# A change to a kernel

A Trainium2 kernel in Tile. Each change is traced through the code before it is run; then its result is given, and at the end why.

## The inputs

From the reference program:

~~~python
D_MODEL = 2048
BATCH = 1
SEQ = 256
DEPTH = 2
N_A_LAYERS = DEPTH // 2
N_B_LAYERS = DEPTH - N_A_LAYERS
SSM_GROUP = 16
SSM_GROUPS = D_MODEL // SSM_GROUP
SSM_STATE = 64
SCAN_CHUNK = 128
HEAD_DIM = 128
N_HEADS = D_MODEL // HEAD_DIM
DILATION_CFG = ((128, 1), (512, 4), (2048, 16))
N_GROUPS = len(DILATION_CFG)
ATTN_BLOCK = 128
D_FF = -(-8 * D_MODEL // (3 * 256)) * 256
EPS = 1e-6
RET_HEADS = 6
RET_W = RET_HEADS * HEAD_DIM
RET_CHUNK = 128
DIFF_HEADS = 4
DIFF_QK = HEAD_DIM // 2
DIFF_W = DIFF_HEADS * HEAD_DIM
Q_BLOCK = 128
LRU_W = 768
LRU_BLOCKS = 8
LRU_BW = LRU_W // LRU_BLOCKS
CONV_W = 4
LRU_C = 8.0
D_MIX = RET_W + DIFF_W + LRU_W
SPLIT_SIZES = (RET_W, RET_W, RET_W, RET_W,
               DIFF_W, DIFF_W, DIFF_W, DIFF_W,
               LRU_W, LRU_W)
D_IN = sum(SPLIT_SIZES)
ROPE_THETA = 10000.0
_drawn_inputs = setup_inputs
def setup_inputs(seed=0):
    out = dict(first_inputs(seed))
    for name, value in second_inputs(seed + 1).items():
        if name != "x":
            out[name + "_2"] = value
    return out
def setup_inputs(seed=0):
    import zlib
    import numpy as np
    out = dict(_drawn_inputs(seed))
    spreads = {}
    factors = {'mix_norm': 2.716,
     'ssm_a_re': 200.0,
     'kv_norm': 3.837,
     'k_norm': 8.0,
     'q_norm': 8.0,
     'diff_lambda_k1_2': 3.469,
     'diff_subln_g_2': 15.852,
     'lru_ba_2': 200.0,
     'lru_bx_2': 64.0,
     'lru_conv_b_2': 8.0,
     'lru_wa_2': 2.698,
     'post_norm_g_2': 3.33}
    for name, (base, spread) in spreads.items():
        noise = np.random.default_rng([zlib.crc32(name.encode()), seed]).standard_normal(out[name].shape)
        drawn = base * np.exp(spread * noise) if base else spread * noise
        out[name] = jnp.asarray(drawn.astype(out[name].dtype))
    for name, factor in factors.items():
        out[name] = (out[name] * factor).astype(out[name].dtype)
    return out
~~~

## The kernel

This version passes the check below. Parts that the changes do not touch are left out, as marked.

~~~python
import math
from contextlib import ExitStack
import concourse.bass as bass
import concourse.tile as tile
from concourse import mybir
from concourse._compat import with_exitstack
from concourse.masks import make_identity
F32 = mybir.dt.float32
F32R = mybir.dt.float32r
BF16 = mybir.dt.bfloat16
I32 = mybir.dt.int32
AF = mybir.ActivationFunctionType
ALU = mybir.AluOpType
AX = mybir.AxisListType
PSUM = bass.MemoryType.PSUM
EPS = 1e-6
D = 2048
KT = D // 128
WB = (2, 4)
VD, WD = 1, 1
class Ctx:
    pass
def load_unit(k, W, r0, nk, c0, cw):
    nc = k.nc
    raw = k.wraw.tile([128, 4, 512], F32, name="wraw")
# ... lines 26 to 30 left out
    for a in range(0, nk, 2):
        n = min(2, nk - a)
        hi = k.whi.tile([128, 2, 512], F32R, name="whi")
        lo = k.wlo.tile([128, 2, 512], F32R, name="wlo")
        nc.scalar.copy(hi[:, :n, :cw], raw[:, a:a + n, :cw])
        nc.vector.tensor_tensor(
            lo[:, :n, :cw], raw[:, a:a + n, :cw], hi[:, :n, :cw].bitcast(F32), ALU.subtract
        )
        for j in range(n):
            parts.append((hi[:, j, :cw], lo[:, j, :cw]))
    return parts
def gemm(k, xT, groups, W, c0, cw, ps=None):
    nc = k.nc
    xh, xl = xT
    if ps is None:
        ps = [k.psg.tile([128, 512], F32, name="psg") for _ in range(2)]
# ... lines 47 to 60 left out
def kgroups(n=KT, row0=0, kt0=0):
    return [[(kt0 + j, row0 + j * 128) for j in range(i, min(i + 4, n))] for i in range(0, n, 4)]
def split_transposed(k, src, dst, kts, gain=None):
    nc = k.nc
    hi, lo = dst
    for i0 in range(0, len(kts), 2):
        pt = k.psm.tile([128, 2, 256], F32, name="psm")
        pair = kts[i0:i0 + 2]
        for i, kt in enumerate(pair):
            for t in range(2):
                nc.tensor.transpose(pt[:, i, t * 128:(t + 1) * 128], src(t, i0 + i), k.ident)
        n = len(pair)
        if gain is None:
            h, l = hi[:, pair[0]:pair[0] + n, :], lo[:, pair[0]:pair[0] + n, :]
            nc.scalar.copy(h, pt[:, :n, :])
            nc.vector.tensor_tensor(l, pt[:, :n, :], h.bitcast(F32), ALU.subtract)
        else:
            for i, kt in enumerate(pair):
                gcol = gain[:, kt:kt + 1]
                nc.scalar.activation(hi[:, kt, :], pt[:, i, :], AF.Copy, scale=gcol)
                nc.vector.scalar_tensor_tensor(
                    lo[:, kt, :], pt[:, i, :], gcol, hi[:, kt, :].bitcast(F32), ALU.mult, ALU.subtract
                )
def act_pair(k, slot):
    p = k.act[slot]
    return (p.tile([128, KT, 256], F32R, name=f"act{slot}_hi"), p.tile([128, KT, 256], F32R, name=f"act{slot}_lo"))
def load_gain(k, vec):
    g = k.small.tile([128, KT], F32, name="gain")
    k.nc.scalar.dma_start(g, vec.rearrange("(k p) -> p k", p=128))
    return g
def rstd_of(k, ss, n, cols):
    nc = k.nc
    r = k.small.tile([128, 16], F32, name="rstd")
    nc.scalar.activation(r[:, :cols], ss, AF.Sqrt, scale=1.0 / n, bias=k.eps)
    nc.vector.reciprocal(r[:, :cols], r[:, :cols])
    return r
def x_stats(k):
    nc = k.nc
    ss = k.small.tile([128, 2], F32, name="ss")
    for t in range(2):
        part = k.small.tile([128, 4], F32, name="sspart")
        for n in range(4):
            junk = k.small.tile([128, 512], BF16, name="junk")
            nc.scalar.activation(junk, k.x[:, t, n * 512:(n + 1) * 512], AF.Square, accum_out=part[:, n:n + 1])
        nc.vector.tensor_reduce(ss[:, t:t + 1], part, AX.X, ALU.add)
    return rstd_of(k, ss, D, 2)
def x_transposed(k, gain, slot):
    xT = act_pair(k, slot)
    split_transposed(k, lambda t, kt: k.x[:, t, kt * 128:(kt + 1) * 128], xT, list(range(KT)), gain)
    return xT
@with_exitstack
def ffn(ctx, k, layer):
    nc, I = k.nc, k.I
    work = ctx.enter_context(k.tc.tile_pool(name="ffnw", bufs=2))
# ... lines 115 to 120 left out
    for s0 in range(0, nch, 4):
        n = min(4, nch - s0)
        mid = act_pair(k, 0)
        for c in range(s0, s0 + n):
            pg = gemm(k, xT, kgroups(), wgu, c * 512, 512)
            sil = []
            for t in range(2):
                s = work.tile([128, 512], F32, name="sil")
                nc.scalar.activation(s, pg[t], AF.Silu, scale=rstd[:, t:t + 1])
                sil.append(s)
            pu = gemm(k, xT, kgroups(), wgu, dff + c * 512, 512)
            m = work.tile([128, 2, 512], F32, name="midt")
# ... lines 133 to 135 left out
        for nn in range(4):
            pd = gemm(k, mid, kgroups(4 * n, s0 * 512), wd, nn * 512, 512)
            for t in range(2):
                xs = k.x[:, t, nn * 512:(nn + 1) * 512]
                nc.vector.tensor_tensor(xs, xs, pd[t], ALU.add)
def exp_col(k, pool, x):
    nc = k.nc
    n = pool.tile([128, 1], F32, name="ec_n")
    p = pool.tile([128, 1], F32, name="ec_p")
    ni = pool.tile([128, 1], I32, name="ec_i")
    nc.vector.tensor_scalar(x, x, 88.0, -87.0, ALU.min, ALU.max)
    nc.vector.tensor_scalar(n, x, math.log2(math.e), MAGIC, ALU.mult, ALU.add)
    nc.vector.tensor_scalar(n, n, -MAGIC, None, ALU.add)
    for c in (0.693359375, -2.12194440e-4):
        nc.vector.scalar_tensor_tensor(x, n, -c, x, ALU.mult, ALU.add)
    nc.vector.memset(p, 1.0 / math.factorial(8))
    for m in range(7, -1, -1):
        nc.vector.tensor_scalar(p, p, x, 1.0 / math.factorial(m), ALU.mult, ALU.add)
    nc.vector.tensor_scalar(n, n, 127.0, 8388608.0, ALU.add, ALU.mult)
    nc.vector.tensor_copy(ni, n)
    nc.vector.tensor_tensor(p, p, ni.bitcast(F32), ALU.mult)
    return p
def s5(k):
    nc, tc, I = k.nc, k.tc, k.I
    top = ExitStack()
    sA = top.enter_context(tc.tile_pool(name="s5a", bufs=1, side="right"))
    low = ExitStack()
    sB = low.enter_context(tc.tile_pool(name="s5b", bufs=1, side="right"))
    dr = top.enter_context(tc.tile_pool(name="s5d", bufs=1, space=bass.MemoryType.DRAM))
    ident = k.ident
    def cmul(out, t, a, b, c, d, sign, eng=None):
        e = eng or nc.vector
        e.tensor_tensor(out, a, b, ALU.mult)
        e.tensor_tensor(t, c, d, ALU.mult)
        e.tensor_tensor(out, out, t, ALU.add if sign > 0 else ALU.subtract)
    ar, ai = (sB.tile([128, 64], F32, name=n) for n in ("ar", "ai"))
    dt = sB.tile([128, 1], F32, name="dt")
    gain = sB.tile([128, 16], F32, name="s5gain")
    dsk = sB.tile([128, 16], F32, name="s5d")
    braw = k.x[:, 0, :].rearrange("p (r q h) -> p r q h", r=2, h=16)
    craw = k.x[:, 1, :].rearrange("p (r h q) -> p r h q", r=2, h=16)
    xs = sA.tile([64, 4, D], F32, name="S")
    xr = I["x"][0].rearrange("(c j) f -> c j f", j=4)
    nc.sync.dma_start(dt, I["ssm_log_dt"][0].rearrange("(g o) -> g o", o=1))
    nc.sync.dma_start(ai, I["ssm_a_im"][0])
    nc.sync.dma_start(ar, I["ssm_a_re"][0])
    nc.sync.dma_start(gain, I["mix_norm"][0].rearrange("(g h) -> g h", h=16))
    for j in range(4):
        nc.sync.dma_start(xs[:, j, :], xr[:, j, :])
    for r, n in enumerate(("re", "im")):
        nc.sync.dma_start(braw[:, r], I["ssm_b_" + n][0])
    nc.sync.dma_start(dsk, I["ssm_d"][0].rearrange("(g h) -> g h", h=16))
    for r, n in enumerate(("re", "im")):
        nc.sync.dma_start(craw[:, r], I["ssm_c_" + n][0])
    for r in range(2):
        nc.gpsimd.tensor_tensor(
            braw[:, r], braw[:, r], gain.unsqueeze(1).to_broadcast([128, 64, 16]), ALU.mult
        )
    pad = sA.tile([128, 2, 64, 2, 64], F32, name="pad")
    nc.gpsimd.memset(pad[64:128, 0], 0.0)
    nc.gpsimd.memset(pad[0:64, 1], 0.0)
    dtv = exp_col(k, sB, dt)
    lr, th, sn, cs, em, nr, den, w0, tq, ang, cre = (
        sB.tile([128, 64], F32, name="p_" + n)
        for n in ("lr", "th", "sn", "cs", "em", "nr", "den", "w0", "tq", "ang", "cre")
    )
    mag, cim = th, ang
    nc.vector.tensor_scalar(ang, ai, dtv, None, ALU.mult)
    reduce_angle(k, sB, ang, 64, wide=False)
    nc.vector.tensor_scalar(w0, ang, 0.5, None, ALU.mult)
    sincos(k, sB, ang, 64, sn, cs)
    nc.scalar.activation(w0, w0, AF.Sin)
    nc.vector.tensor_scalar(lr, ar, -1e-4, None, ALU.min)
    nc.vector.tensor_scalar(th, lr, dtv, 0.5, ALU.mult, ALU.mult)
    nc.scalar.activation(th, th, AF.Tanh)
    nc.vector.tensor_scalar(em, th, -1.0, 1.0, ALU.mult, ALU.add)
    nc.vector.reciprocal(em, em)
    nc.vector.scalar_tensor_tensor(em, th, 2.0, em, ALU.mult, ALU.mult)
    pw = sB.tile([128, 4, 2, 64], F32, name="pw")
    nc.vector.tensor_scalar(mag, em, 1.0, None, ALU.add)
    nc.vector.tensor_tensor(pw[:, 3, 0], mag, cs, ALU.mult)
    nc.vector.tensor_tensor(pw[:, 3, 1], mag, sn, ALU.mult)
    t2 = sB.tile([128, 2, 64], F32, name="t2")
    for o, a, e in ((2, 3, 1), (0, 2, 2)):
        ar_, ai_ = pw[:, a:a + e, 0], pw[:, a:a + e, 1]
        br_, bi_ = (pw[:, a, r].unsqueeze(1).to_broadcast([128, e, 64]) for r in range(2))
        cmul(pw[:, o:o + e, 0], t2[:, :e], ar_, br_, ai_, bi_, -1)
        cmul(pw[:, o:o + e, 1], t2[:, :e], ar_, bi_, ai_, br_, 1)
    nc.vector.scalar_tensor_tensor(w0, w0, -2.0, w0, ALU.mult, ALU.mult)
    nc.vector.tensor_tensor(nr, em, cs, ALU.mult)
    nc.vector.tensor_tensor(nr, nr, w0, ALU.add)
    ni = pw[:, 3, 1]
    cmul(den, tq, lr, lr, ai, ai, 1)
    nc.vector.reciprocal(den, den)
    cmul(cre, tq, nr, lr, ni, ai, 1)
    cmul(cim, tq, ni, lr, nr, ai, -1)
    nc.vector.tensor_tensor(cre, cre, den, ALU.mult)
    nc.vector.tensor_tensor(cim, cim, den, ALU.mult)
    pc = sB.tile([128, 2, 4, 64], F32, name="pc")
    t4 = sB.tile([128, 4, 64], F32, name="t4")
    def b1(a):
        return a.unsqueeze(1).to_broadcast([128, 4, 64])
    cmul(pc[:, 0], t4, pw[:, :, 0], b1(cre), pw[:, :, 1], b1(cim), -1)
    cmul(pc[:, 1], t4, pw[:, :, 0], b1(cim), pw[:, :, 1], b1(cre), 1)
    ss = sA.tile([64, 4], F32, name="ss")
    xn = sA.tile([64, 64, 2, 4, 16], F32, name="M")
    flat = xn.rearrange("p a b c d -> p (a b c d)")
    for j in range(4):
        nc.scalar.activation(flat[:, j * D:(j + 1) * D], xs[:, j, :], AF.Square, accum_out=ss[:, j:j + 1])
    rs = sA.tile([64, 4], F32, name="rs")
    nc.scalar.activation(rs, ss, AF.Sqrt, scale=1.0 / D, bias=k.eps[:64])
    nc.vector.reciprocal(rs, rs)
    for j in range(4):
        o, i = xn[:, :, :, j, :], xs[:, j, :].rearrange("p (a g h) -> p g a h", a=2, h=16)
        if j < 2:
            nc.scalar.activation(o, i, AF.Copy, scale=rs[:, j:j + 1])
        else:
            nc.vector.tensor_scalar(o, i, rs[:, j:j + 1], None, ALU.mult)
    def scatter(pt, dst, dve):
        for gh in range(2):
            for half in range(2):
                o, i = dst(slice(64 * gh, 64 * gh + 64), gh, half), pt[64 * half:64 * half + 64, :, 64 * gh:64 * gh + 64]
                if 2 * gh + half < dve:
                    nc.vector.tensor_copy(o, i)
                else:
                    nc.scalar.copy(o, i)
    def turn(src, dst, dve=0):
        pt = k.psm.tile([128, 4, 128], F32, name="psm")
        for i in range(4):
            nc.tensor.transpose(pt[:, i, :], src(i), ident)
        scatter(pt, dst, dve)
    def into_pad(ri, a):
        return lambda rows, gh, half: pad[rows, gh, :, ri, a + half:a + 8:2].rearrange("p g i -> p i g")
    U = sA.tile([128, 64, 64], F32, name="U")
    for g0 in range(0, 64, 8):
        pt = k.psm.tile([128, 8, 64], F32, name="psm")
        for i in range(8):
            nc.tensor.transpose(pt[:, i, :], xn[:, g0 + i].rearrange("p a c d -> p (a c d)"), ident[:64, :64])
        nc.scalar.copy(U[:, g0:g0 + 8, :], pt)
    A1 = sA.tile([128, 2, 64], F32, name="A1")
    A2 = sA.tile([128, 2, 64], F32, name="A2")
    pt = k.psm.tile([128, 128], F32, name="psm")
    nc.tensor.transpose(pt, pw[:, 0].rearrange("p r q -> p (r q)"), ident)
    for gh in range(2):
        rows = slice(64 * gh, 64 * gh + 64)
        for r in range(2):
            nc.scalar.copy(A1[rows, r], pt[0:64, rows])
            nc.scalar.activation(A2[rows, r], pt[64:128, rows], AF.Copy, scale=1.0 if r else -1.0)
    vpool = sB.tile([128, 2, 16, 64], F32, name="bb")
    for ri in range(2):
        for p0 in range(0, 64, 16):
            if p0 == 48:
                eng = nc.gpsimd
                vb = vpool[:, ri].rearrange("p a (j h) -> p a j h", j=4)
                t0 = sB.tile([128, 16, 4, 16], F32, name="s5tp")
            else:
                eng = nc.vector
                vb = sB.tile([128, 16, 4, 16], F32, name="vb", bufs=2)
                t0 = sB.tile([128, 16, 4, 16], F32, name="s5t", bufs=2)
            def b4(r):
                return braw[:, r, p0:p0 + 16, :].unsqueeze(2).to_broadcast([128, 16, 4, 16])
            def l4(r):
                return pc[:, r, :, p0:p0 + 16].rearrange("p j q -> p q j").unsqueeze(3).to_broadcast([128, 16, 4, 16])
            if ri == 0:
                cmul(vb, t0, b4(0), l4(0), b4(1), l4(1), -1, eng)
            else:
                cmul(vb, t0, b4(0), l4(1), b4(1), l4(0), 1, eng)
            vf = vb.rearrange("p (a q) j h -> p a (q j h)", q=2)
            for i0 in (0, 4):
                turn(lambda i: vf[:, i0 + i, :], into_pad(ri, p0 + 2 * i0), VD)
    S = sA.tile([128, 64, 2, 64], F32, name="S")
    nc.gpsimd.memset(S[:, 0], 0.0)
    for ri in range(2):
        for g0 in range(0, 64, 16):
            ps = [k.psg.tile([128, 8, 64], F32, name="psg") for _ in range(2)]
            for gh in range(2):
                for i in range(16):
                    nc.tensor.matmul(
                        ps[i // 8][64 * gh:64 * gh + 64, i % 8, :], pad[:, gh, g0 + i, ri, :], U[:, g0 + i, :],
                        start=True, stop=True,
                    )
            for i in range(2):
                g = g0 + 8 * i
                nc.scalar.copy(S[:, 1:64, ri, g:g + 8], ps[i][:, :, 0:63].rearrange("p g c -> p c g"))
    def bch(a):
        return a.unsqueeze(1).to_broadcast([128, 16, 64])
    wst = sA.tile([128, 8, 16, 64], F32, name="M")
    nc.scalar.mul(craw[:, 1], craw[:, 1], -1.0)
    for ri in range(2):
        for l in range(4):
            if l == 0:
                wb = craw[:, ri]
            else:
                wb = wst[:, 2 * (l - 1) + ri]
                t0 = sB.tile([128, 16, 64], F32, name="s5t", bufs=2)
                cr, ci = bch(pw[:, 4 - l, 0]), bch(pw[:, 4 - l, 1])
                if ri == 0:
                    cmul(wb, t0, craw[:, 0], cr, craw[:, 1], ci, 1)
                else:
                    cmul(wb, t0, craw[:, 1], cr, craw[:, 0], ci, -1)
            wf = wb.rearrange("p (a b) q -> p a (b q)", b=2)
            for i0 in (0, 4):
                turn(lambda i: wf[:, i0 + i, :], into_pad(ri, l * 16 + 2 * i0), WD)
    bb = sB.tile([128, 2, 16, 64], F32, name="bb")
    bv = braw.rearrange("p r q h -> p r h q")
    bT = wst[:, 6:8].rearrange("p r h q -> p (r h q)").rearrange("p (r h q) -> p r h q", r=2, h=16)
    for ri in range(2):
        t0 = sB.tile([128, 16, 64], F32, name="s5tp")
        cmul(bb[:, ri], t0, bv[:, 0], bch(cim if ri else cre), bv[:, 1], bch(cre if ri else cim), 1 if ri else -1, nc.gpsimd)
        bf = bb[:, ri].rearrange("p (a b) q -> p a (b q)", b=2)
        for i0 in (0, 4):
            turn(
# ... lines 348 to 350 left out
    dT = sA.tile([128, 2, 2, 8], F32, name="dT")
    eye = sA.tile([128, 16], F32, name="eye")
    nc.vector.tensor_tensor(dsk, dsk, gain, ALU.mult)
    pt = k.psm.tile([16, 128], F32, name="psm")
    nc.tensor.transpose(pt, dsk, ident)
    nc.gpsimd.memset(dT, 0.0)
    nc.gpsimd.memset(eye, 0.0)
    pv = pt.rearrange("p (a b q i) -> p a b q i", a=2, b=2, q=4)
    for q in range(4):
        r = slice(32 * q, 32 * q + 16)
        nc.scalar.copy(dT[r], pv[:, :, :, q, :])
        nc.gpsimd.tensor_copy(eye[r], ident[r, r])
    low.close()
    k.act = [k.ctx.enter_context(tc.tile_pool(name="acta", bufs=1))]
    load_x(k)
    M = sA.tile([128, 2, 64, 64], F32, name="M")
    nc.gpsimd.memset(M[:, 0], 0.0)
    zb = sA.tile([128, 512], BF16, name="zb")
    nc.gpsimd.memset(zb, 0.0)
    def bank(ps, start):
        nc.tensor.matmul(ps.rearrange("p a b -> p (a b)"), zb[:, 0:128], zb, start=start, stop=not start)
    for half in range(2):
        for gh in range(2):
            ps = k.psm.tile([128, 8, 64], F32, name="psm")
            bank(ps, True)
            for i in range(8):
                for r in range(2):
                    for q in range(4):
                        g = half * 32 + q * 8 + i
                        nc.tensor.matmul(
                            ps[32 * q:32 * q + 16, i, :], bT[:, r, :, g], pad[:, gh, g, r, :], start=False, stop=False
                        )
            bank(ps, False)
            kd = sA.tile([128, 8, 64], F32, name="kd", bufs=2)
            nc.scalar.copy(kd, ps)
            dg = sA.tile([128, 8, 16], F32, name="dg", bufs=2)
            nc.gpsimd.tensor_tensor(
                dg, eye.unsqueeze(1).to_broadcast([128, 8, 16]),
                dT[:, gh, half].unsqueeze(2).to_broadcast([128, 8, 16]), ALU.mult,
            )
            nc.gpsimd.tensor_tensor(kd[:, :, 0:16], kd[:, :, 0:16], dg, ALU.add)
            kp = dr.tile([16, 32, 64], F32, name=f"kp{half}{gh}")
            for q in range(4):
# ... lines 394 to 397 left out
    for a in (0, 32):
        gs = slice(a, a + 32)
        for c in range(1, 63):
            G, N = S[:, c, :, gs], S[:, c + 1, :, gs]
            t1 = sA.tile([128, 2, 32], F32, name=f"sc1_{a}", bufs=2)
            t2 = sA.tile([128, 2, 32], F32, name=f"sc2_{a}", bufs=2)
# ... lines 404 to 410 left out
    def own(kb):
        pool, nm = (k.psg, "psg") if kb < 4 else (k.psm, "psm")
        ps = pool.tile([128, 8, 64], F32, name=nm)
        bank(ps, True)
        for gh in range(2):
            rows = slice(64 * gh, 64 * gh + 64)
            for i in range(8):
                g = kb * 8 + i
                nc.tensor.matmul(ps[rows, i, :], U[rows, g, :], M[rows, 0, g, :], start=False, stop=False)
        return ps
    ys = [own(kb) for kb in range(early)]
    def states(kbs):
        for gh in range(2):
            rows = slice(64 * gh, 64 * gh + 64)
            for kb in kbs:
                for i in range(8):
                    for r in range(2):
                        g = kb * 8 + i
                        nc.tensor.matmul(
                            ys[kb][rows, i, :], S[:, :, r, g], pad[:, gh, g, r, :], start=False, stop=False
                        )
        for kb in kbs:
            bank(ys[kb], False)
    for kb in range(8):
        if kb >= early:
            ys.append(own(kb))
        if kb % 2 == 0 and kb < early:
            states((kb, kb + 1))
# ... lines 439 to 446 left out
        pt = k.psm.tile([128, 4, 2, 64], F32, name="psm")
        for l in range(4):
            nc.tensor.transpose(pt[:, l].rearrange("p a c -> p (a c)"), yg[:, l, fs], ident)
        for gh in range(2):
            hi = gT[0][:, gh * 8 + kb, :].rearrange("p (c l) -> p l c", l=4)
            lo = gT[1][:, gh * 8 + kb, :].rearrange("p (c l) -> p l c", l=4)
            nc.scalar.copy(hi, pt[:, :, gh])
            nc.vector.tensor_tensor(lo, pt[:, :, gh], hi.bitcast(F32), ALU.subtract)
    top.close()
    return gT
@with_exitstack
def glu(ctx, k, gT):
    nc = k.nc
    w = k.I["w_glu"][0]
    work = ctx.enter_context(k.tc.tile_pool(name="gluw", bufs=2))
    groups = [[(j, j * 128) for j in range(a, a + 4)] for a in (0, 8, 4, 12)]
    for n in range(4):
        pg = gemm(k, gT, groups, w, D + n * 512, 512)
        sig = []
        for t in range(2):
            s = work.tile([128, 512], F32, name="sig")
            nc.scalar.activation(s, pg[t], AF.Sigmoid)
            sig.append(s)
        pv = gemm(k, gT, groups, w, n * 512, 512)
        for t in range(2):
            nc.vector.tensor_tensor(sig[t], sig[t], pv[t], ALU.mult)
            xs = k.x[:, t, n * 512:(n + 1) * 512]
            nc.vector.tensor_tensor(xs, xs, sig[t], ALU.add)
HEADS = 16
HCH = 4
DIL = ((128, 1), (512, 4), (2048, 16))
def attn_slope(g, h):
    return 2.0 ** (-8.0 * (h * 3 + g + 1) / 48.0)
def head_norm(k, pool, ps, rstd):
    nc = k.nc
    kk = pool.tile([128, 2, 4, 128], F32, name="kk")
    ss = k.small.tile([128, 8], F32, name="hss")
    for t in range(2):
        nc.scalar.activation(kk[:, t].rearrange("p a b -> p (a b)"), ps[t], AF.Copy, scale=rstd[:, t:t + 1])
        for h in range(4):
            junk = k.small.tile([128, 128], F32, name="hjunk")
            nc.vector.scalar_tensor_tensor(
                junk, kk[:, t, h, :], 1.0, kk[:, t, h, :], ALU.mult, ALU.mult,
                accum_out=ss[:, t * 4 + h:t * 4 + h + 1],
            )
    r = rstd_of(k, ss, 128, 8)
    kf = kk.rearrange("p t h d -> p (t h) d")
    nc.vector.tensor_tensor(kf, kf, r[:, :8].unsqueeze(2).to_broadcast([128, 8, 128]), ALU.mult)
    return kk
def heads_transposed(k, pool, kk, gcol, name):
    nc = k.nc
    out = pool.tile([128, 4, 256], F32, name=name)
    for h0 in (0, 2):
        pt = k.psm.tile([128, 2, 256], F32, name="psm")
        for i in range(2):
            for t in range(2):
                nc.tensor.transpose(pt[:, i, t * 128:(t + 1) * 128], kk[:, t, h0 + i, :], k.ident)
        nc.scalar.activation(out[:, h0:h0 + 2, :], pt, AF.Copy, scale=gcol)
    return out
@with_exitstack
def attention(ctx, k):
    nc, I = k.nc, k.I
    p1 = ctx.enter_context(k.tc.tile_pool(name="at1", bufs=1))
    p2 = ctx.enter_context(k.tc.tile_pool(name="at2", bufs=2))
    dist = p1.tile([128, 3, 384], F32, name="dist")
    nc.scalar.dma_start(dist, k.C["c_dist"].rearrange("p (g c) -> p g c", g=3))
    kg = p1.tile([128, 1], F32, name="kg")
    nc.scalar.dma_start(kg, I["k_norm"].rearrange("(d o) -> d o", o=1))
    qg = p1.tile([128, 3], F32, name="qg")
# ... lines 516 to 518 left out
    xq, xkv = act_pair(k, 0), act_pair(k, 1)
    def xs(t, kt):
        return k.x[:, t, kt * 128:(kt + 1) * 128]
    split_transposed(k, xs, xkv, list(range(KT)), gkv)
    split_transposed(k, xs, xq, list(range(KT)), gq)
    rstd = x_stats(k)
    wkv, wq, wo = I["w_kv"], I["w_q"][0], I["w_o"][0]
    def project(hc):
# ... lines 527 to 530 left out
        for g in range(3):
            qq = head_norm(k, p2, gemm(k, xq, kgroups(), wq, g * 2048 + c0, 512), rstd)
            qT.append(heads_transposed(k, p2 if g == 0 else p1, qq, qg[:, g:g + 1], f"qT{g}"))
        vv = p2.tile([128, 2, 512], F32, name="vv")
        ps = gemm(k, xkv, kgroups(), wkv, 2048 + c0, 512)
        for t in range(2):
            nc.scalar.activation(vv[:, t, :], ps[t], AF.Copy, scale=rstd[:, t:t + 1])
        return kT, qT, vv
    def heads(hc, kT, qT, vv):
        ah = p1.tile([128, 4, 256], F32R, name="attT_hi")
        al = p1.tile([128, 4, 256], F32R, name="attT_lo")
        for h in range(4):
            s = p2.tile([128, 3, 384], F32, name="s")
            for g in range(3):
                ps = k.psm.tile([128, 512], F32, name="psm")
                nc.tensor.matmul(ps[:, 0:128], qT[g][:, h, 0:128], kT[:, h, 0:128], start=True, stop=True)
                nc.tensor.matmul(ps[:, 128:384], qT[g][:, h, 128:256], kT[:, h, :], start=True, stop=True)
                nc.vector.scalar_tensor_tensor(
                    s[:, g, :], dist[:, g, :], -attn_slope(g, hc * 4 + h), ps[:, 0:384], ALU.mult, ALU.add
                )
            nm = k.small.tile([128, 2], F32, name="nm")
            sm = k.small.tile([128, 2], F32, name="sm")
            spans = ((0, 128), (128, 384))
            for t, (a, b) in enumerate(spans):
                nc.vector.tensor_reduce(nm[:, t:t + 1], s[:, :, a:b], AX.XY, ALU.max)
            nc.vector.tensor_scalar(nm, nm, -1.0, None, ALU.mult)
            for t, (a, b) in enumerate(spans):
                nc.scalar.activation(
                    s[:, :, a:b], s[:, :, a:b], AF.Exp, bias=nm[:, t:t + 1], accum_out=sm[:, t:t + 1]
                )
            nc.vector.reciprocal(sm, sm)
            p = p2.tile([128, 384], F32, name="p")
# ... lines 563 to 566 left out
            pt = k.psm.tile([128, 512], F32, name="psm")
            for i in range(3):
                nc.tensor.transpose(pt[:, i * 128:(i + 1) * 128], p[:, i * 128:(i + 1) * 128], k.ident)
            pT = p2.tile([128, 384], F32, name="pT")
            nc.scalar.copy(pT, pt[:, :384])
            if h % 2 == 0:
                po = k.psm.tile([128, 2, 256], F32, name="psm")
            i = h % 2
            v0, v1 = vv[:, 0, h * 128:(h + 1) * 128], vv[:, 1, h * 128:(h + 1) * 128]
            nc.tensor.matmul(po[:, i, 0:128], v0, pT[:, 0:128], start=True, stop=True)
            nc.tensor.matmul(po[:, i, 128:256], v0, pT[:, 128:256], start=True, stop=False)
            nc.tensor.matmul(po[:, i, 128:256], v1, pT[:, 256:384], start=False, stop=True)
            if i == 1:
                nc.scalar.copy(ah[:, h - 1:h + 1, :], po)
                nc.vector.tensor_tensor(al[:, h - 1:h + 1, :], po, ah[:, h - 1:h + 1, :].bitcast(F32), ALU.subtract)
        return ah, al
    def output(hc, aT):
        for n in range(4):
            po = gemm(k, aT, kgroups(4, hc * 512), wo, n * 512, 512)
            for t in range(2):
                xs = k.x[:, t, n * 512:(n + 1) * 512]
                nc.vector.tensor_tensor(xs, xs, po[t], ALU.add)
    aT = None
    for hc in range(HCH):
# ... lines 591 to 594 left out
        if aT is None:
            aT = heads(hc, *pj)
        else:
            prev, aT = aT, heads(hc, *pj)
            output(hc - 1, prev)
    output(HCH - 1, aT)
TWO_PI = 2.0 * math.pi
MAGIC = 1.5 * 2.0 ** 23
CW = (6.28125, 0.0019350051879882812, 3.0199160050561733e-07)
def reduce_angle(k, pool, a, cols, wide=True):
    nc = k.nc
    n = pool.tile([128, cols], F32, name="ra_n")
# ... lines 607 to 612 left out
    nh = pool.tile([128, cols], F32, name="ra_h")
    nl = pool.tile([128, cols], F32, name="ra_l")
# ... lines 615 to 621 left out
def sincos(k, pool, a, cols, sin, cos):
    nc = k.nc
    clip = 3.1415925
    nc.vector.tensor_scalar(a, a, clip, -clip, ALU.min, ALU.max)
    nc.scalar.activation(sin, a, AF.Sin)
    c = pool.tile([128, cols], F32, name="sc_c")
    nc.vector.tensor_scalar(c, a, math.pi / 2, None, ALU.is_gt)
    nc.vector.scalar_tensor_tensor(c, c, -TWO_PI, a, ALU.mult, ALU.add)
    nc.vector.tensor_scalar(c, c, math.pi / 2, clip, ALU.add, ALU.min)
    nc.scalar.activation(cos, c, AF.Sin)
def rope_tables(k):
    nc = k.nc
    with k.tc.tile_pool(name="ropetmp", bufs=1) as tmp:
        pi = tmp.tile([128, 2], I32, name="posi")
        nc.scalar.dma_start(pi, k.I["positions_2"][0].rearrange("(t p) -> p t", p=128))
        pf = tmp.tile([128, 2], F32, name="posf")
        nc.vector.tensor_copy(pf, pi)
        inv = tmp.tile([128, 96], F32, name="inv")
        nc.scalar.dma_start(inv, k.C["c_inv"])
        a = tmp.tile([128, 192], F32, name="ang")
# ... lines 642 to 644 left out
        sn = tmp.tile([128, 2, 96], F32, name="sn")
        cs = tmp.tile([128, 2, 96], F32, name="cs")
        sincos(k, tmp, a, 192, sn.rearrange("p t n -> p (t n)"), cs.rearrange("p t n -> p (t n)"))
        out = []
        for o, n in ((0, 64), (64, 32)):
            c = k.const.tile([128, 2, 2, n], F32, name=f"rcos{n}")
            s = k.const.tile([128, 2, 2, n], F32, name=f"rsin{n}")
            for t in range(2):
                nc.vector.tensor_copy(c[:, t], cs[:, t, o:o + n].unsqueeze(1).to_broadcast([128, 2, n]))
                nc.vector.tensor_scalar(s[:, t, 0, :], sn[:, t, o:o + n], -1.0, None, ALU.mult)
                nc.vector.tensor_copy(s[:, t, 1, :], sn[:, t, o:o + n])
            out.append((c, s))
    return out
def lru_consts(k):
    nc = k.nc
    out = k.const.tile([96, 2, 8], F32, name="ls8")
    with k.tc.tile_pool(name="lsp", bufs=1) as tmp:
        lam = tmp.tile([96, 16], F32, name="lsl")
# ... lines 663 to 665 left out
        z = tmp.tile([96, 16], F32, name="lsz")
        q = tmp.tile([96, 16], F32, name="lsq")
        r = tmp.tile([96, 16], F32, name="lsr")
# ... lines 669 to 684 left out
def diff_lambdas(k):
    nc = k.nc
    out = k.const.tile([128, 2], F32, name="dlam")
    with k.tc.tile_pool(name="dlp", bufs=1) as tmp:
        e = tmp.tile([128, 2, 2], F32, name="dle")
        for i in (1, 2):
            ab = []
            for nm in ("q", "k"):
                a = tmp.tile([128, 2, 64], F32, name=f"dl{nm}{i}")
                src = k.I[f"diff_lambda_{nm}{i}_2"].rearrange("l d -> (l d)")
                nc.scalar.dma_start(a.rearrange("p l d -> p (l d)"), src.unsqueeze(0).to_broadcast([128, 128]))
                ab.append(a)
            nc.vector.tensor_tensor(ab[0], ab[0], ab[1], ALU.mult)
            nc.vector.tensor_reduce(e[:, i - 1, :], ab[0], AX.X, ALU.add)
# ... lines 699 to 703 left out
def lam_init(l):
    return 0.8 - 0.6 * math.exp(-0.3 * l)
def rope(k, pool, q, tab, heads, n):
    nc = k.nc
    c, s = tab
    for t in range(2):
        tmp = pool.tile([128, heads, 2, n], F32, name="ropet")
        qv = q[:, t, :heads * 2 * n].rearrange("p (h r n) -> p h r n", h=heads, r=2)
        for r in range(2):
            nc.vector.tensor_tensor(
                tmp[:, :, r, :], qv[:, :, 1 - r, :], s[:, t, r].unsqueeze(1).to_broadcast([128, heads, n]), ALU.mult
            )
        nc.vector.tensor_tensor(qv, qv, c[:, t].unsqueeze(1).to_broadcast([128, heads, 2, n]), ALU.mult)
        nc.vector.tensor_tensor(qv, qv, tmp, ALU.add)
def cols_transposed(k, pool, src, n, name):
    nc = k.nc
    out = pool.tile([128, n, 256], F32, name=name)
    for h0 in range(0, n, 2):
        pt = k.psm.tile([128, 2, 256], F32, name="psm")
        for i in range(2):
            for t in range(2):
                nc.tensor.transpose(
                    pt[:, i, t * 128:(t + 1) * 128], src[:, t, (h0 + i) * 128:(h0 + i + 1) * 128], k.ident
                )
        nc.scalar.copy(out[:, h0:h0 + 2, :], pt)
    return out
def rms_rows(k, o, heads):
    nc = k.nc
    ss = k.small.tile([128, 16], F32, name="rss")
    n = 2 * heads
    for t in range(2):
        for h in range(heads):
            junk = k.small.tile([128, 128], F32, name="hjunk")
            a = o[:, t, h * 128:(h + 1) * 128]
            nc.vector.scalar_tensor_tensor(
                junk, a, 1.0, a, ALU.mult, ALU.mult, accum_out=ss[:, t * heads + h:t * heads + h + 1]
            )
    r = rstd_of(k, ss[:, :n], 128, n)
    for t in range(2):
        ov = o[:, t, :].rearrange("p (h d) -> p h d", d=128)
        nc.vector.tensor_tensor(
            ov, ov, r[:, t * heads:(t + 1) * heads].unsqueeze(2).to_broadcast([128, heads, 128]), ALU.mult
        )
OFF = {}
# ... lines 748 to 753 left out
def mixer(ctx, k, l):
    nc, I, tc = k.nc, k.I, k.tc
    p1 = ctx.enter_context(tc.tile_pool(name="mx1", bufs=1))
    causal = p1.tile([128, 384], F32, name="causal")
# ... lines 758 to 762 left out
    mixed = p1.tile([128, 2, D], F32, name="mixed")
    def project(name, dst, func=AF.Copy):
        off, w = OFF[name]
        cw = 512 if w == 512 else 384
        for c in range(0, w, cw):
            ps = gemm(k, xT, kgroups(), win, off + c, cw)
            for t in range(2):
                nc.scalar.activation(dst[:, t, c:c + cw], ps[t][:, :cw], func, scale=rstd[:, t:t + 1])
    def gate(name, base, slot):
        w = OFF[name][1]
        g = buf(slot)
        project(name, g, AF.Silu)
        m = mixed[:, :, base:base + w]
        nc.vector.tensor_tensor(m, m, g[:, :, :w], ALU.mult)
    def lru(lx):
        cw_ = p1.tile([96, 4, 8], F32, name="convw")
        nc.scalar.dma_start(cw_, I["lru_conv_w_2"][l].rearrange("j (n p) -> p j n", p=96))
        vec = p1.tile([96, 3, 8], F32, name="lruv")
        for i, nm in enumerate(("lru_conv_b_2", "lru_ba_2", "lru_bx_2")):
            nc.scalar.dma_start(vec[:, i, :], I[nm][l].rearrange("(n p) -> p n", p=96))
        wg = p1.tile([96, 2, 8, 96], F32, name="in1")
        for i, nm in enumerate(("lru_wa_2", "lru_wx_2")):
            nc.scalar.dma_start(wg[:, i], I[nm][l].rearrange("n k j -> k n j"))
        b0 = k.act[l].tile([96, 2, 8, 256], F32, name=f"act{l}_hi")
        b1 = k.act[l].tile([96, 2, 8, 256], F32, name=f"act{l}_lo")
        xc, a2 = b0[:, 0], b0[:, 1]
        for n0 in range(0, 8, 2):
            pt = k.psm.tile([96, 2, 256], F32, name="psm")
            for i in range(2):
                for t in range(2):
                    nc.tensor.transpose(
                        pt[:, i, t * 128:(t + 1) * 128], lx[:, t, (n0 + i) * 96:(n0 + i + 1) * 96], k.ident
                    )
            for i in range(2):
                n = n0 + i
                c = xc[:, n, :]
                nc.scalar.activation(c, pt[:, i, :], AF.Identity, scale=cw_[:, 3, n:n + 1], bias=vec[:, 0, n:n + 1])
                for j in range(3):
                    sh = 3 - j
# ... lines 802 to 805 left out
        for n in range(8):
            pg = k.psm.tile([96, 2, 256], F32, name="psm")
            for i in range(2):
                nc.tensor.matmul(pg[:, i, :], wg[:, i, n, :], xc[:, n, :], start=True, stop=True)
                nc.scalar.activation(gates[i][:, n, :], pg[:, i, :], AF.Sigmoid, bias=vec[:, 1 + i, n:n + 1])
        r, gi = gates
        nc.vector.tensor_tensor(gi, gi, xc, ALU.mult)
        th = xc
        for n in range(8):
            nc.scalar.activation(th[:, n, :], r[:, n, :], AF.Tanh, scale=k.ls8[:, l, n:n + 1])
        for n in range(8):
            nc.scalar.activation(r[:, n, :], r[:, n, :], AF.Exp, scale=k.ls8[:, l, n:n + 1])
        nc.vector.tensor_tensor(a2, r, r, ALU.mult)
        f = "p n t -> p (n t)"
        nc.vector.scalar_tensor_tensor(
            th.rearrange(f), a2.rearrange(f), 1.0, th.rearrange(f), ALU.add, ALU.mult
        )
        nc.scalar.activation(th, th, AF.Sqrt, scale=-1.0)
        nc.vector.tensor_tensor(gi, gi, th, ALU.mult)
        for n in range(8):
            nc.vector.tensor_tensor_scan(a2[:, n, :], r[:, n, :], gi[:, n, :], 0.0, ALU.mult, ALU.add)
        for n0 in range(0, 8, 4):
            for t in range(2):
                pt = k.psm.tile([128, 4, 96], F32, name="psm")
                for i in range(4):
                    nc.tensor.transpose(pt[:, i, :], a2[:, n0 + i, t * 128:(t + 1) * 128], k.ident[:96, :96])
                nc.scalar.copy(
                    mixed[:, t, 1280 + n0 * 96:1280 + (n0 + 4) * 96], pt.rearrange("p a b -> p (a b)")
                )
    def retention(rq, rk, rv):
# ... lines 836 to 839 left out
        for h in range(6):
            decay = p1.tile([128, 384], F32, name="decay", bufs=2)
            nc.scalar.dma_start(decay, k.C["c_decay"][:, h * 384:(h + 1) * 384])
            ps = k.psm.tile([128, 512], F32, name="psm")
            nc.tensor.matmul(ps[:, 0:256], kT[:, h, 0:128], qT[:, h, :], start=True, stop=True)
            nc.tensor.matmul(ps[:, 256:384], kT[:, h, 128:256], qT[:, h, 128:256], start=True, stop=True)
            s = p1.tile([128, 384], F32, name="rs", bufs=2)
            nc.vector.tensor_tensor(s, ps[:, 0:384], decay, ALU.mult)
            po = k.psm.tile([128, 2, 128], F32, name="psm")
            v = [rv[:, t, h * 128:(h + 1) * 128] for t in range(2)]
            nc.tensor.matmul(po[:, 0, :], s[:, 0:128], v[0], start=True, stop=True)
            nc.tensor.matmul(po[:, 1, :], s[:, 128:256], v[0], start=True, stop=False)
            nc.tensor.matmul(po[:, 1, :], s[:, 256:384], v[1], start=False, stop=True)
            nc.scalar.copy(mixed[:, :, h * 128:(h + 1) * 128], po)
        rms_rows(k, mixed[:, :, 0:768], 6)
    def diff(dq, dk, dv):
# ... lines 856 to 860 left out
        for h in range(4):
            s = p1.tile([128, 2, 384], F32, name="ds", bufs=2)
            for c in range(2):
                ps = k.psm.tile([128, 512], F32, name="psm")
                a = slice(64 * c, 64 * c + 64)
                nc.tensor.matmul(ps[:, 0:128], qT[a, h, 0:128], kT[a, h, 0:128], start=True, stop=True)
                nc.tensor.matmul(ps[:, 128:384], qT[a, h, 128:256], kT[a, h, :], start=True, stop=True)
                nc.vector.tensor_tensor(s[:, c, :], ps[:, 0:384], causal, ALU.add)
            nm = k.small.tile([128, 2, 2], F32, name="dnm")
            sm = k.small.tile([128, 2, 2], F32, name="dsm")
            for t, (a, b) in enumerate(spans):
                nc.vector.tensor_reduce(nm[:, t, :], s[:, :, a:b], AX.X, ALU.max)
            nc.vector.tensor_scalar(nm, nm, -0.125, None, ALU.mult)
            for t, (a, b) in enumerate(spans):
                for c in range(2):
                    nc.scalar.activation(
                        s[:, c, a:b], s[:, c, a:b], AF.Exp, bias=nm[:, t, c:c + 1], scale=0.125,
                        accum_out=sm[:, t, c:c + 1],
                    )
            nc.vector.reciprocal(sm, sm)
            nc.vector.tensor_scalar(sm[:, :, 1], sm[:, :, 1], k.dlam[:, l:l + 1], None, ALU.mult)
            w = p1.tile([128, 384], F32, name="dw")
# ... lines 883 to 887 left out
            pt = k.psm.tile([128, 512], F32, name="psm")
            for i in range(3):
                nc.tensor.transpose(pt[:, i * 128:(i + 1) * 128], w[:, i * 128:(i + 1) * 128], k.ident)
            wT = p1.tile([128, 384], F32, name="rs", bufs=2)
            nc.scalar.copy(wT, pt[:, :384])
            po = k.psm.tile([128, 2, 128], F32, name="psm")
# ... lines 894 to 900 left out
        sg = p1.tile([128, 128], F32, name="subln")
# ... lines 902 to 906 left out
    def buf(i):
        return p1.tile([128, 2, 768], F32, name=f"in{i}")
# ... lines 909 to 922 left out
    def mixed_T(a, b):
        split_transposed(k, lambda t, i: mixed[:, t, a + i * 128:a + (i + 1) * 128], mT, list(range(a // 128, b // 128)))
# ... lines 925 to 931 left out
    y = k.act[1 - l].tile([128, 2, D], F32, name=f"act{1 - l}_lo")
    ss = k.small.tile([128, 2, 4], F32, name="yss")
    for n in range(4):
        po = gemm(k, mT, kgroups(), wout, n * 512, 512)
        for t in range(2):
            ys = y[:, t, n * 512:(n + 1) * 512]
            nc.vector.tensor_copy(ys, po[t])
            junk = k.small.tile([128, 512], BF16, name="junk")
            nc.scalar.activation(junk, po[t], AF.Square, accum_out=ss[:, t, n:n + 1])
    s1 = k.small.tile([128, 2], F32, name="ss")
    nc.vector.tensor_reduce(s1, ss, AX.X, ALU.add)
    r = rstd_of(k, s1, D, 2)
    pg = k.act[1 - l].tile([128, D], F32, name=f"act{1 - l}_hi")
# ... lines 945 to 951 left out
def load_x(k):
    for t in range(2):
        k.nc.scalar.dma_start(k.x[:, t, :], k.I["x"][0, t * 128:(t + 1) * 128, :])
def store_x(k):
    for t in range(2):
        for h in range(2):
            k.nc.sync.dma_start(
                k.out[0, t * 128:(t + 1) * 128, h * 1024:(h + 1) * 1024], k.x[:, t, h * 1024:(h + 1) * 1024]
            )
# ... lines 961 to 989 left out
def body(ctx, tc, I, C, out, parts=("s5", "ffn0", "attn", "ffn1", "mix0", "mix1")):
    nc = tc.nc
    k = Ctx()
    k.nc, k.tc, k.I, k.C, k.out = nc, tc, I, C, out
    const = ctx.enter_context(tc.tile_pool(name="const", bufs=1))
    k.psg = ctx.enter_context(tc.tile_pool(name="psg", bufs=4, space=PSUM))
    k.psm = ctx.enter_context(tc.tile_pool(name="psm", bufs=4, space=PSUM))
    k.ident = const.tile([128, 128], F32, name="ident")
    make_identity(nc, k.ident)
    k.eps = const.tile([128, 1], F32, name="eps")
    nc.vector.memset(k.eps, EPS)
    k.x = const.tile([128, 2, D], F32, name="x")
# ... lines 1002 to 1005 left out
    else:
        k.act = [ctx.enter_context(tc.tile_pool(name="acta", bufs=1))]
        load_x(k)
    k.wraw = ctx.enter_context(tc.tile_pool(name="wraw", bufs=WB[0]))
    k.whi = ctx.enter_context(tc.tile_pool(name="whi", bufs=WB[1]))
    k.wlo = ctx.enter_context(tc.tile_pool(name="wlo", bufs=WB[1]))
    k.act.append(ctx.enter_context(tc.tile_pool(name="actb", bufs=1)))
    k.small = ctx.enter_context(tc.tile_pool(name="small", bufs=2))
    k.const = ctx.enter_context(tc.tile_pool(name="const2", bufs=1))
# ... lines 1015 to 1030 left out
_OUT = ((1, 256, 2048), "float32")
def kernel(**inputs):
# ... lines 1033 to 1036 left out
    arrays, I, C = {}, {}, {}
    for group, given in ((I, inputs), (C, constants())):
        for name, value in given.items():
            a = np.ascontiguousarray(value)
            arrays[f"in_{name}"] = a
            group[name] = nc.dram_tensor(f"in_{name}", a.shape, mybir.dt.from_np(a.dtype), kind="ExternalInput").ap()
    out = nc.dram_tensor("out_0", _OUT[0], mybir.dt.from_np(np.dtype(_OUT[1])), kind="ExternalOutput").ap()
# ... lines 1044 to 1048 left out
~~~

## The check

Each version is built for the chip and then run in the instruction-level simulator with its race detector on. The run must end, and the outputs must be finite and agree with the reference within bounds. A version can fail by a data race, a semaphore race, a deadlock, NaN or inf, wrong values, a read of memory that it has not written, or a refusal by the build. The simulator fills memory that was never written with NaN and refuses most reads of bytes that still belong to an earlier tile. Tile gives a tile its slot at its first write; tiles of one tag take their slots in the order in which the code first writes them, while other ready work may be reordered; a deadlock over slots is found when the kernel is built.

## Change 1, to the kernel above

~~~diff
--- before.py
+++ after.py
@@ -193,7 +193,9 @@
         )
     pad = sA.tile([128, 2, 64, 2, 64], F32, name="pad")
     nc.gpsimd.memset(pad[64:128, 0], 0.0)
-    nc.gpsimd.memset(pad[0:64, 1], 0.0)
+    zero = sA.tile([64, 1], F32, name="zero")
+    nc.vector.memset(zero, 0.0)
+    nc.scalar.copy(pad[0:64, 1].rearrange("p a b c -> p (a b c)"), zero.to_broadcast([64, 64 * 128]))
     dtv = exp_col(k, sB, dt)
     lr, th, sn, cs, em, nr, den, w0, tq, ang, cre = (
         sB.tile([128, 64], F32, name="p_" + n)
@@ -232,25 +234,40 @@
     nc.vector.tensor_tensor(cre, cre, den, ALU.mult)
     nc.vector.tensor_tensor(cim, cim, den, ALU.mult)
     pc = sB.tile([128, 2, 4, 64], F32, name="pc")
-    t4 = sB.tile([128, 4, 64], F32, name="t4")
+    vpool = sB.tile([128, 2, 16, 64], F32, name="bb")
+    t4 = vpool[:, 0, 0:4]
     def b1(a):
         return a.unsqueeze(1).to_broadcast([128, 4, 64])
     cmul(pc[:, 0], t4, pw[:, :, 0], b1(cre), pw[:, :, 1], b1(cim), -1)
     cmul(pc[:, 1], t4, pw[:, :, 0], b1(cim), pw[:, :, 1], b1(cre), 1)
     ss = sA.tile([64, 4], F32, name="ss")
+    U = sA.tile([128, 64, 64], F32, name="U")
     xn = sA.tile([64, 64, 2, 4, 16], F32, name="M")
-    flat = xn.rearrange("p a b c d -> p (a b c d)")
+    junk = U[0:64].rearrange("p a b -> p (a b)")
     for j in range(4):
-        nc.scalar.activation(flat[:, j * D:(j + 1) * D], xs[:, j, :], AF.Square, accum_out=ss[:, j:j + 1])
+        nc.vector.tensor_copy(xn[:, :, :, j, :], xs[:, j, :].rearrange("p (a g h) -> p g a h", a=2, h=16))
+        nc.scalar.activation(junk[:, 0:D], xs[:, j, :], AF.Square, accum_out=ss[:, j:j + 1])
+    def u_turn(g0, pool, nm):
+        pt = pool.tile([128, 8, 64], F32, name=nm)
+        for i in range(8):
+            nc.tensor.transpose(pt[:, i, :], xn[:, g0 + i].rearrange("p a c d -> p (a c d)"), ident[:64, :64])
+        return pt
+    upt = [u_turn(8 * i, *((k.psg, "psg") if i < 4 else (k.psm, "psm"))) for i in range(7)]
     rs = sA.tile([64, 4], F32, name="rs")
     nc.scalar.activation(rs, ss, AF.Sqrt, scale=1.0 / D, bias=k.eps[:64])
     nc.vector.reciprocal(rs, rs)
-    for j in range(4):
-        o, i = xn[:, :, :, j, :], xs[:, j, :].rearrange("p (a g h) -> p g a h", a=2, h=16)
-        if j < 2:
-            nc.scalar.activation(o, i, AF.Copy, scale=rs[:, j:j + 1])
-        else:
-            nc.vector.tensor_scalar(o, i, rs[:, j:j + 1], None, ALU.mult)
+    rx = sA.tile([64, 2, 4, 16], F32, name="rx")
+    nc.vector.tensor_copy(rx, rs.unsqueeze(1).unsqueeze(3).to_broadcast([64, 2, 4, 16]))
+    R = sA.tile([128, 64], F32, name="R")
+    pt = k.psm.tile([128, 64], F32, name="psm")
+    nc.tensor.matmul(pt, rx.rearrange("p a c d -> p (a c d)"), ident[:64, :64], start=True, stop=True)
+    nc.scalar.copy(R, pt)
+    for i in (4, 5, 6, 7, 0, 1, 2, 3):
+        if i == 7:
+            upt.append(u_turn(56, k.psm, "psm"))
+        nc.vector.tensor_tensor(
+            U[:, 8 * i:8 * i + 8, :], upt[i], R.unsqueeze(1).to_broadcast([128, 8, 64]), ALU.mult
+        )
     def scatter(pt, dst, dve):
         for gh in range(2):
             for half in range(2):
@@ -266,12 +283,6 @@
         scatter(pt, dst, dve)
     def into_pad(ri, a):
         return lambda rows, gh, half: pad[rows, gh, :, ri, a + half:a + 8:2].rearrange("p g i -> p i g")
-    U = sA.tile([128, 64, 64], F32, name="U")
-    for g0 in range(0, 64, 8):
-        pt = k.psm.tile([128, 8, 64], F32, name="psm")
-        for i in range(8):
-            nc.tensor.transpose(pt[:, i, :], xn[:, g0 + i].rearrange("p a c d -> p (a c d)"), ident[:64, :64])
-        nc.scalar.copy(U[:, g0:g0 + 8, :], pt)
     A1 = sA.tile([128, 2, 64], F32, name="A1")
     A2 = sA.tile([128, 2, 64], F32, name="A2")
     pt = k.psm.tile([128, 128], F32, name="psm")
@@ -281,7 +292,6 @@
         for r in range(2):
             nc.scalar.copy(A1[rows, r], pt[0:64, rows])
             nc.scalar.activation(A2[rows, r], pt[64:128, rows], AF.Copy, scale=1.0 if r else -1.0)
-    vpool = sB.tile([128, 2, 16, 64], F32, name="bb")
     for ri in range(2):
         for p0 in range(0, 64, 16):
             if p0 == 48:
~~~

### Trace

1. The diff, hunk by hunk.
 - Pad: a new `zero` [64,1] in sA is set by Vector. A ScalarE copy of it, broadcast, replaces the GpSimd memset of `pad[0:64, 1]`.
 - `t4`: it becomes `vpool[:, 0, 0:4]`, and `vpool` (tag "bb", sB) is declared earlier.
 - `U` is declared earlier, and `junk` is its first 64 partitions.
 - `xn` (tag "M") now receives raw `xs` through Vector copies, and the squares go to `junk`.
 - Transposes: seven groups of eight are held in PSUM, four under "psg" and three under "psm". The eighth comes inside the multiply loop.
 - New `rx` [64,2,4,16] and `R` [128,64], with one matmul into a "psm" tile.
 - Eight Vector multiplies write `U`. The old transpose loop, the old normalisation and the old `vpool` line go.

2. Is the zero fill legal and complete? `pad[0:64, 1]` has shape [64,64,2,64], so its flattened free size is 8192 = 64*128, matching `to_broadcast([64, 64 * 128])`. The source is written by `nc.vector.memset(zero, 0.0)` before it is read. ScalarE reads and writes SBUF at partitions 0 to 63, and 8192 is below the 64K free limit. The region stays the off-diagonal half, since `into_pad` writes only `pad[rows, gh]` with rows 64*gh onward. Rows 0:64 with gh=1 therefore receive nothing else and keep the zeros for the later matmuls.

3. Does the `t4` alias collide with `vpool`'s own data? `vpool[:, 0, 0:4]` is [128,4,64], the shape `cmul(pc[:, 0], t4, ...)` needs. Both products write the scratch before the add or subtract reads it. The next writer of those bytes is GpSimd at ri=0, p0=48, through `vb = vpool[:, ri]...`. It is the same tile object, so Tile sees the cross-engine write-after-read and orders it. Nothing reads t4 after the two pc products. The later tile `bb` shares the tag with one buffer; its first write comes after the p0=48 turns for ri=1 have read `vpool`. No cycle, because those turns do not need `bb`.

4. `junk` against `U`. Four ScalarE squares write `junk[:, 0:D]`, 2048 fp32, inside the 4096 available; only `ss` is kept. The Vector multiplies later overwrite every column of `U` on all 128 partitions. ScalarE-then-Vector is write-after-write on one tile, tracked. No reader of `U` precedes the multiplies: the first is the S matmul, `U[:, g0 + i, :]`.

5. Layout of `xn`. For each j, `xn[:, :, :, j, :]` is [64,64,2,16], and the source rearranged `p (a g h) -> p g a h` is [64,64,2,16] too. Four trips fill all j before `xn[:, g0 + i]` is transposed as (a c d) = 2*4*16 = 128 columns. Each transpose gives [128,64] in PSUM, with partition index (a, j, h) and column c.

6. Does R carry the matching scale? `rs` [64,4] with two unsqueezes is [64,1,4,1], broadcast to [64,2,4,16]; flattened, column (a, j, h) of row c holds rs[c, j]. The Trainium skill's TensorE page says a matmul gives lhsT.T @ rhs, so `pt[m, c] = rx[c, m]`: K=64, M=128, N=64. Thus R[(a,j,h), c] = rs[c,j], exactly the scale the removed code applied to x before transposing. Scaling after the transpose agrees up to rounding. `start=True, stop=True` is a closed group in its own tile.

7. PSUM slots. Each transpose tile is 8*64*4 = 2048 bytes, one bank. First trip: i=0 takes a psg slot; i=3 the last psg slot. Then i=4, 5, 6 take three psm slots, and `pt` for R takes the fourth. All eight banks are now live. Could the eighth group deadlock? Multiply order is 4, 5, 6, 7, 0, 1, 2, 3. At i==4 Vector reads upt[4], which frees its slot; `u_turn(56, ...)` first writes a psm tile afterwards, in that slot. Multiply 4 waits for R, R waits for `pt`, and `pt` waits for rx, which comes earlier on Vector and depends on no further PSUM slot. `rs` needs the squares, Sqrt and the reciprocal. At i=7 the list has seven entries, so the append makes index 7 valid. The chain has no back edge.

8. After the loop, the A1 `pt` and the `turn` tiles take psm slots freed by R's copy and by multiplies 5, 6 and 7. The S section's psg tiles wait for multiplies 0 to 3, all earlier in the code. Is a bank shared by two engines at once? Each live tile has its own bank, and Vector reads a tile only after its transposes, by tracked dependency, so the collision warned of on the skill's PSUM page does not arise.

9. Operand legality of the multiply: output in SBUF, `upt[i]` in PSUM, R in SBUF broadcast over eight groups, all [128,8,64]. The PSUM page allows a VectorE instruction at most one PSUM tensor input; here there is exactly one. Row starts are all at partition 0.

10. Tag rotation in sA. `wst` reuses "M" after the last transposes of `xn`, including the 56 group; `S` reuses "S" after `xs` has been read by the copies and squares. Those readers precede the new owners in the code and need nothing from them.

11. Space. sA gains 4 + 512 + 256 = 772 bytes per partition, or 800 if `zero` rounds to 32 bytes. sB loses t4's 4*64*4 = 1024. While both pools are open the total shrinks. After `low.close()` the act pool may take 2*16*256*4 = 32768 bytes. The printed sB tiles exceed that: bb 8192, vb and s5t 8192 each, s5tp 4096, pw and pc 2048 each, the p_ tiles 2816, and ar, ai and t2 512 each, about 37 KB. So the earlier phase remains the peak, and it went down. The sA tiles count in both phases.

12. Weighing: shapes, scale mapping, slot order and aliasing all close. The riskiest access is the eighth transpose group taking a psm slot with all eight banks held. It closes because the loop starts at i=4, so that slot's reader precedes the line `upt.append(u_turn(56, k.psm, "psm"))`. The forecast is that the version builds, runs and agrees with the reference.

Verdict before the run: it passes the check (chance of passing: 88 in 100).

### Result

The version passed the check.

## Why change 1 passed

A near version deadlocked:

~~~text
DeadlockException: Deadlock detected!
Tile bb_953 (needed by I-955, InstTensorTensor from kernel.py::168) is waiting for a slot of tag 'bb' (without tag= or offset=, a tile's tag is its name) of pool 's5b' (bufs=1); all of that tag's slots are held by bb_192.
Tile psm_288 (needed by I-289, InstMatmult from kernel.py::264) is waiting for a slot of tag 'psm' (without tag= or offset=, a tile's tag is its name) of pool 'psm' (bufs=4); all of that tag's slots are held by psm_246, psm_255, psm_264, psm_273.
[cut]
~~~

From that version to this one:

~~~diff
--- before.py
+++ after.py
@@ -248,11 +248,10 @@
         nc.vector.tensor_copy(xn[:, :, :, j, :], xs[:, j, :].rearrange("p (a g h) -> p g a h", a=2, h=16))
         nc.scalar.activation(junk[:, 0:D], xs[:, j, :], AF.Square, accum_out=ss[:, j:j + 1])
-    upt = []
-    for g0 in range(0, 64, 8):
-        pool, nm = (k.psg, "psg") if g0 < 32 else (k.psm, "psm")
+    def u_turn(g0, pool, nm):
         pt = pool.tile([128, 8, 64], F32, name=nm)
         for i in range(8):
             nc.tensor.transpose(pt[:, i, :], xn[:, g0 + i].rearrange("p a c d -> p (a c d)"), ident[:64, :64])
-        upt.append(pt)
+        return pt
+    upt = [u_turn(8 * i, *((k.psg, "psg") if i < 4 else (k.psm, "psm"))) for i in range(7)]
     rs = sA.tile([64, 4], F32, name="rs")
     nc.scalar.activation(rs, ss, AF.Sqrt, scale=1.0 / D, bias=k.eps[:64])
@@ -265,4 +264,6 @@
     nc.scalar.copy(R, pt)
     for i in (4, 5, 6, 7, 0, 1, 2, 3):
+        if i == 7:
+            upt.append(u_turn(56, k.psm, "psm"))
         nc.vector.tensor_tensor(
             U[:, 8 * i:8 * i + 8, :], upt[i], R.unsqueeze(1).to_broadcast([128, 8, 64]), ALU.mult
~~~

The place most likely to break is the PSUM slot for the `R` matmul. Every multiply reads `R`, so `pt` for `R` needs a "psm" slot before any multiply can release one.

The near version wrote all eight transpose groups first: four in "psg", four in "psm". Its message shows the four "psm" slots held by psm_246, psm_255, psm_264 and psm_273, with psm_288, needed by an InstMatmult at line 264, waiting. The second hunk starts with `nc.scalar.copy(R, pt)` at line 265 of that version, so line 264 is the `R` matmul and psm_288 is its `pt`. The holders are released only after multiplies that need `R`, which closes the cycle. bb_953 waiting on bb_192 is likely downstream: readers of `vpool` use `turn`, which also needs "psm" slots.

The passing line is `for i in range(7)]`. Groups 4, 5 and 6 take three "psm" slots and `R`'s `pt` takes the fourth. `nc.scalar.copy(R, pt)` is then the last reader of `pt`, and `if i == 7:` puts the eighth group after `R`, so it waits only for work that can finish.

The deciding rule comes from the message and from Tile's order of first writes: a tile waits while all `bufs=4` slots of its tag are held.

On a chip. No chip run of this version is shown, and a pass in the simulator leaves that open.

The trace in hindsight. The forecast was right. Step 7 decided it: three groups plus `pt` fill "psm", and multiply 4 needs no further slot.

Step 7, "in that slot", is false: `nc.scalar.copy(R, pt)` precedes multiply 4, so `pt`'s slot is free first.

Step 8, "freed by R's copy and by multiplies 5, 6 and 7", repeats that slip: with the eighth group in `pt`'s slot, the later "psm" tiles take the slots that multiplies 4 to 7 free.

Step 12, "It closes because the loop starts at i=4", is false: the near version has the same loop order and deadlocked; `range(7)` leaves the slot for `R`, and the eighth group can use `pt`'s.

Step 11, "ar, ai and t2 512 each", is false: `ar` and `ai` are 64*4 = 256 bytes each. The listed sum is then 36608 bytes, still above 32768.

The pass settles the space and slot doubts.

To carry over. When a change keeps many PSUM tiles live until a value computed through one more tile of the same tag is ready, count that tag's slots at that tile's first write and check that one is free without needing the value itself.
